# A change to a kernel

A Trainium2 kernel in raw Bass. Each change is traced through the code before it is run; then its result is given, and at the end why.

## The inputs

From the reference program:

~~~python
D_MODEL = 2048
BATCH = 1
SEQ = 256
DEPTH = 1
HEAD_DIM = 128
N_HEADS_DIFF = 6
N_HEADS_MOBA = 4
N_HEADS_DIL = 6
N_SELF_HEADS = N_HEADS_DIFF + N_HEADS_MOBA + N_HEADS_DIL
W_DIFF = N_HEADS_DIFF * HEAD_DIM
W_MOBA = N_HEADS_MOBA * HEAD_DIM
W_DIL = N_HEADS_DIL * HEAD_DIM
MIX_WIDTH = W_DIFF + W_MOBA + W_DIL
DIFF_QK_DIM = HEAD_DIM // 2
Q_BLOCK = 128
MOBA_BLOCK = 256
MOBA_TOPK = 3
MOBA_Q_CHUNK = 64
DIL_PAIRS = ((128, 1), (512, 4), (2048, 16))
DIL_BLOCK = 128
N_BUCKETS = 32
REL_MAX_DIST = 2048
N_MEM = 256
N_MEM_HEADS = 4
MEM_WIDTH = N_MEM_HEADS * HEAD_DIM
D_FF = 5632
CONV_WIDTH = 3
NORM_EPS = 1e-6
NEG_INF = -1e30
MIX_WIDTH_2 = D_MODEL
NSA_HEADS = 8
NSA_KV_HEADS = 2
HEAD_DIM_2 = MIX_WIDTH_2 // 2 // NSA_HEADS
NSA_WIDTH = NSA_HEADS * HEAD_DIM_2
GQA_GROUP = NSA_HEADS // NSA_KV_HEADS
KV_WIDTH = NSA_KV_HEADS * HEAD_DIM_2
ROPE_DIM = HEAD_DIM_2 // 4
ROPE_THETA = 500000.0
CMP_LEN = 32
CMP_STRIDE = 16
CMP_HIDDEN = 2 * HEAD_DIM_2
SEL_LEN = 64
def setup_inputs(seed=0):
    out = dict(first_inputs(seed))
    for name, value in second_inputs(seed + 1).items():
        if name != "x":
            out[name + "_2"] = value
    return out
def setup_inputs(seed=0):
    import zlib
    import numpy as np
    out = dict(_drawn_inputs(seed))
    spreads = {}
    factors = {'g_mix': 2.874,
     'diff_subln': 4.049,
     'g_cross': 8.0,
     'g_mem': 8.0,
     'g_ffn': 3.803,
     'conv_b': 8.0,
     'ff1_pre_g_2': 4.503,
     'ff1_post_g_2': 6.37,
     'mix_pre_g_2': 3.498,
     'mix_post_g_2': 13.6,
     'cmp_pos_k_2': 8.0,
     'nsa_gate_b_2': 50.085,
     'conv_b_2': 3.144,
     'rg_b_a_2': 54.164,
     'rg_b_i_2': 40.398,
     'attn_out_g_2': 27.918,
     'rec_out_g_2': 27.885,
     'ff2_pre_g_2': 22.925,
     'ff2_post_g_2': 37.391,
     'ple_pre_g_2': 34.612,
     'ple_post_g_2': 25.516,
     'cmp_pos_v_2': 6.571}
    for name, (base, spread) in spreads.items():
        noise = np.random.default_rng([zlib.crc32(name.encode()), seed]).standard_normal(out[name].shape)
        drawn = base * np.exp(spread * noise) if base else spread * noise
        out[name] = __import__('jax').numpy.asarray(drawn.astype(out[name].dtype))
    for name, factor in factors.items():
        out[name] = (out[name] * factor).astype(out[name].dtype)
    return out
~~~

## The kernel

This version passes the check below. Parts that the changes do not touch are left out, as marked.

~~~python
import math
from contextlib import ExitStack
import numpy as np
import concourse.bass as bass
from concourse import mybir
F32 = mybir.dt.float32
F32R = mybir.dt.float32r
I32 = mybir.dt.int32
ALU = mybir.AluOpType
ACT = mybir.ActivationFunctionType
AX_X = mybir.AxisListType.X
P = 128
# ... lines 13 to 45 left out
for _name, _cbs, _upc in PHASES:
    PH[_name] = dict(name=_name, u0=_u, c0=_c, cbs=_cbs, upc=_upc)
    _u += LONE_UNITS.get(_name, _cbs * _upc)
# ... lines 49 to 111 left out
    add = np.tile(np.where(dist >= 0, 0.0, NEG), (16, 1))
# ... lines 113 to 116 left out
class Chain:
    def __init__(self, eng, sem):
        self.eng, self.sem, self.n, self.reg = eng, sem, 0, 0
    def tick(self, ins):
        ins.then_inc(self.sem, 1)
        self.n += 1
    def wait(self):
        self.eng.wait_ge(self.sem, self.n + self.reg)
    def __call__(self, ins):
        self.tick(ins)
        self.wait()
# ... lines 128 to 132 left out
def run_blocks(eng, ph, block, chain=None, per=0, peel=0):
# ... lines 134 to 148 left out
def program(nc, a, out):
    with ExitStack() as ctx:
# ... lines 151 to 166 left out
        X = sb("X", "x", [P, DC, T])
# ... lines 168 to 170 left out
        HF = sb("HF", "h", [P, FC * 512])
        HFc = HF[:, :].rearrange("p (c t) -> p c t", t=T)
# ... lines 173 to 175 left out
        S = sb("S", "s", [P, 2688])
        RSTD = sb("RSTD", "rstd", [P, T])
# ... lines 178 to 180 left out
        SM = sb("SM", "sm", [P, 64])
# ... lines 182 to 188 left out
        xs_hi, xs_lo = sem("xs_hi"), sem("xs_lo")
# ... lines 190 to 197 left out
        dve_chain = sem("dve_chain")
# ... lines 199 to 231 left out
        r_ev, r_sig, r_h, y_done = sem("r_ev"), sem("r_sig"), sem("r_h"), sem("y_done")
# ... lines 233 to 237 left out
        YG = HFc[:, 52:68, :]
# ... lines 239 to 271 left out
        N = {n: i for i, n in enumerate(NORMS)}
        PRE = {n: i for i, n in enumerate(["mix", "cross", "ffn", "ff1_pre", "mix_pre", "ff2_pre", "ple_pre"])}
        POOLED = {n: i for i, n in enumerate(n for n in NORMS if n not in PRE and n not in ("attn", "rec"))}
        OPS = [("mix", 16), ("attn1", 13), ("mem", 16), ("cross", 16), ("catt", 4), ("ffn", 16),
               ("ff1", 16), ("mixp", 16), ("nsa", 16), ("ff2", 16), ("p", 1), ("ple", 16), ("pl", 1)]
        FIRST_X = {n: i for i, n in enumerate(["ff1_pre", "mix_pre", "ff2_pre", "ple_pre"])}
        POSTS = {n: i for i, n in enumerate(["final", "ff1_post", "mix_post", "ff2_post", "ple_post"])}
        UNDER = {"final": "down", "ff1_post": "ff1_down", "mix_post": "wo_r", "ff2_post": "ff2_down", "ple_post": "ple_pl"}
        HALF_T1 = {n: i + 1 for i, n in enumerate(["final", "ff1_post", "ff2_post", "ple_post"])}
        SRC = {n: 4 * i for i, n in enumerate(["ffn", "final", "ff1_pre", "mix_pre", "ff2_pre",
                                               "ple_pre"])}
        XS = {}
        n = 0
        for name, k in OPS:
            XS[name] = n
            n += k
        BIAS = 12288
        DSQ = 18432
        bias_t = HF[:, BIAS:BIAS + 6144].rearrange("p (h k) -> p h k", h=16)
        QC = [h if h < 6 else (18 + h - 6 if h < 10 else 30 + h - 10) for h in range(16)]
        KC = [6 + h if h < 6 else (22 + h - 6 if h < 10 else 36 + h - 10) for h in range(16)]
        VC = [12 + h if h < 6 else (26 + h - 6 if h < 10 else 42 + h - 10) for h in range(16)]
        S_sb = [S[:, 0:384], S[:, 384:768]]
        P_sb = [S[:, 768:1152], S[:, 1152:1536]]
        Pn = S[:, 1536:1920]
        PT = [S[:, 1920:2304], S[:, 2304:2688]]
        Qrev = [T2[:, 0, :], T2[:, 1, :]]
        def sq_at(name, g):
            first = (8192 if name == "cross" else 9216 if name == "ple_pre" else 5120) + 1024 * (g - 2)
            return S[:, 1024 * g:1024 * (g + 1)] if g < 2 else HF[:, first:first + 1024]
        Vnat = [T1[:, 0, :], T1[:, 1, :]]
        maps = [(p, c) for p in range(16) for c in range(2 if p < 6 else 1)]
        maps_of = [[m for m, (pp, _) in enumerate(maps) if pp == p] for p in range(16)]
        def score_bank(m):
            return 4 + maps[m][1]
        def turned_v(p):
            return acc[:, 6 if p < 6 else 5, 0:T]
        NMX, SUM, RZ = 0, 16, 32
        NEGLAM, LAMS = 48, 50
        MEMF = 8192
        MKV = 12288 // T
        MQ = MKV + 8
        MV = (MQ + 4) * T
        ZG, ZX, ZY = 20, 21, 29
        OF = 37
        OFF = 53 * T
        CBR = OFF
        CBW = 2112
        NV = CBR + 2 * CBW
        NT = NV + 1024
        NP = NT + 448
        NPT = NP + 800
        NC = NPT + 1024
        NGT = NC + 30 + 256
        NSW = NGT + 850
        assert NSW + 33 <= FC * 512
        POS = nc.alloc_sbuf_tensor_at("POS", [32, T], I32, offset=at["h"] + 4 * NP)
        CBRT = nc.alloc_sbuf_tensor_at("CBRT", [P, 2, CBW], F32R, offset=at["h"] + 4 * CBR)
        def windows_at(c, low):
            return CBRT[:, c, 0:2048].rearrange("p (l x) -> p l x", x=64)[:, :, 32 * low:32 * low + 30]
        nsa_e = [HF[:, NGT + 50:NGT + 850], S[:, 0:800]]
        nsa_s = [HF[:, CBR:CBR + 808], HF[:, CBR + 808:CBR + 1616]]
        nsa_p = [HF[:, NP:NP + 800], S[:, 800:1600]]
        POSF, TURNS, RED = (HF[0:32, NP + T * k:NP + T * (k + 1)] for k in (1, 2, 3))
        ANG = HF[0:32, NP + 4 * T:NP + 6 * T]
        T1f, T2f = (t[:, :, :].rearrange("p c t -> p (c t)") for t in (T1, T2))
        WIN = T2f[:, 0:960]
        CPART = S[0:30, 0:2 * T]
        CSUM = S[0:30, 2 * T:3 * T]
        TRIG = T1f[0:32, 512:1024]
        W2 = [T1f[:, 0:256], T1f[:, 256:512]]
        CHID = [T2f[0:30, 0:T], T2f[0:30, T:2 * T]]
        CHIDT = T2f[:, 512:512 + 120].rearrange("p (c j n) -> p c j n", c=2, j=2)
        T1R = sb("T1R", "t1", [P, 4, T], F32R)
        T2R = sb("T2R", "t2", [P, 4, T], F32R)
        XCH = [(T1R if c < 4 else T2R)[:, c % 4, :] for c in range(8)]
        XCL = [HR[:, c // 2, c % 2, :] for c in XC_LO]
        XC = HFc[:, OF + 8:OF + 16, :]
        LA = HFc[:, ZX:ZX + 8, :]
        IX = HF[:, CBR + 1616:CBR + 3664].rearrange("p (c t) -> p c t", t=T)
# ... lines 352 to 357 stand in the diff
            def load_x(g):
                sp.dma_start(X[:, 4 * g:4 * g + 4, :], a["x"].rearrange("(c p) t -> p c t", p=P)[:, 4 * g:4 * g + 4, :])\
                  .then_inc(x_in[g], 16)
            def load(u, more, src):
                if u >= SLOTS:
                    sp.wait_ge(lo_done, more + (u - SLOTS + 1))
                s = u % SLOTS
                w = src.shape[-1]
                sp.dma_start(raw[:, s, :].rearrange("p (k n) -> p k n", n=w), src).then_inc(raw_full[s], 16)
            def stream(name, col, weight, rows=256, width=NB):
                ph = PH[name]
                def first_pair():
                    for u in range(2 * ph["upc"]):
                        src = weight(u % 2)[u // 2 * rows:(u // 2 + 1) * rows, bass.ds(col(u % 2, 0), width)]
                        load(ph["u0"] + u, 0, src.rearrange("(k p) n -> p k n", p=P))
                def block(c, i):
                    if name in PAIRED and isinstance(i, int) and c < 2:
                        if c == 0:
                            first_pair()
                        return
                    for u in range(ph["upc"]):
                        w, first = weight(c), col(c, i)
                        if name == "w_in" and c == 0 and u < 4:
                            load_x(u)
                        src = w[u * rows:(u + 1) * rows, bass.ds(first, width)]
                        load(ph["u0"] + c * ph["upc"] + u, i * (2 * ph["upc"]),
                             src.rearrange("(k p) n -> p k n", p=P))
                run_blocks(sp, ph, block, peel=1 if name == "w_in" or name in PAIRED else 0)
            def plain(w, first=0):
                return (lambda c, i: i * (2 * NB) + (c * NB + first)), (lambda c: w)
            def pairs(g, u, first_u=0):
                return ((lambda c, i: i * NB + ((c // 2) * NB + (first_u if c % 2 else 0))),
                        (lambda c: u if c % 2 else g))
            stream("w_in", *plain(a["w_in"]))
            for s in range(56):
                cb, r = LATE_COLS[s // 8], s % 8
                load(PH["w_in_b"]["u0"] + s, 0,
                     a["w_in"][256 * r:256 * r + 256, NB * cb:NB * cb + NB].rearrange("(k p) n -> p k n", p=P))
            for s, (c, r) in enumerate(OUT_UNITS):
                load(PH["w_out"]["u0"] + s, 0,
                     a["w_out"][256 * r:256 * r + 256, NB * c:NB * c + NB].rearrange("(k p) n -> p k n", p=P))
            stream("w_ck", *plain(a["w_ckv"]))
            stream("w_cq", *plain(a["w_cq"]))
            stream("w_cv", *plain(a["w_ckv"], NB))
            stream("w_co", *plain(a["w_co"]))
            stream("up", *pairs(a["w_up"], a["w_up"], FF))
            stream("down", *plain(a["w_down"]))
            stream("ff1_up", *pairs(a["ff1_w_gate_2"], a["ff1_w_up_2"]))
            stream("ff1_down", *plain(a["ff1_w_down_2"]))
            stream("in_c", *plain(a["w_in_2"], 1024))
            for s, unit in enumerate(STAGE):
                if unit[0] == "w":
                    _, _, col, u = unit
                    src = a["w_in_2"][256 * u:256 * u + 256, col:col + NB].rearrange("(k p) n -> p k n", p=P)
                elif unit[0] == "c":
                    src = a[("cmp_k_w1_2", "cmp_v_w1_2")[unit[1]]][512 * unit[2]:512 * unit[2] + 512, :]\
                        .rearrange("(l p) n -> p l n", p=P)
                elif unit[0] == "g":
                    src = a["w_in_2"][1024 * unit[1]:1024 * unit[1] + 1024, 2560:2560 + P].rearrange("(k p) n -> p k n", p=P)
                else:
                    src = a[("rg_w_a_2", "rg_w_i_2")[unit[1]]].rearrange("h i j -> i h j")
                load(PH["nsa"]["u0"] + s, 0, src)
            for name, row in (("wo_a", 0), ("wo_r", 1024)):
                for n in range(16):
                    c, u = n // 4, n % 4
                    load(PH[name]["u0"] + n, 0,
                         a["w_out_2"][row + 256 * u:row + 256 * u + 256, NB * c:NB * c + NB]
                         .rearrange("(k p) n -> p k n", p=P))
            stream("ff2_up", *pairs(a["ff2_w_gate_2"], a["ff2_w_up_2"]))
            stream("ff2_down", *plain(a["ff2_w_down_2"]))
            for c in range(3):
                load(PH["ple_p"]["u0"] + c, 0, a["w_ple_proj_2"][:, NB * c:NB * c + NB].rearrange("(k p) n -> p k n", p=P))
            stream("ple_gate", *plain(a["w_ple_gate_2"]))
            stream("ple_gb", *plain(a["w_ple_gate_2"], 2 * NB))
            stream("ple_pl", *plain(a["w_ple_proj_2"], 3 * NB))
            for n, (first, last) in enumerate(OUT_GROUPS):
                sp.wait_ge(out_done, n + 1)
                sp.dma_start(out.rearrange("(c p) t -> p c t", p=P)[:, first:last, :], X[:, first:last, :])\
                  .then_inc(out_stored, 16)
            sp.wait_ge(out_stored, 16 * len(OUT_GROUPS))
        @block.tensor
        def _(pe):
            def stat(name, src, bank=7, wait=True):
# ... lines 441 to 443 left out
                if wait:
# ... lines 445 to 497 left out
            def gemm(name, opr, ready, tiles=4, norm=None, after=None, cross=False, half=None, post=False):
# ... lines 499 to 502 left out
                def block(c, i):
# ... lines 504 to 511 left out
                    for v in range(2 * ph["upc"] if paired else ph["upc"]):
# ... lines 513 to 554 left out
                        if cross and u == 3:
                            pe.wait_ge(acc_free, ph["c0"])
                            stat("cross", colsum, bank=(bank_of(ph["c0"]) + 4) % 8 + 3, wait=False)
# ... lines 558 to 652 left out
            for s, (c, r) in enumerate(OUT_UNITS):
# ... lines 654 to 660 left out
                if s == 25:
                    stat("mem", colsum, wait=False)
# ... lines 663 to 910 left out
            for n in range(16):
# ... lines 912 to 917 left out
                if n == 3:
                    stat("attn", colsum, wait=False)
            for n in range(16):
# ... lines 921 to 926 left out
                if n == 2:
                    pe.wait_ge(var_ready, N["attn"] + 1)
                    stat("rec", colsum, wait=False)
# ... lines 930 to 940 left out
        def _(act):
# ... lines 942 to 1284 left out
            def gate_sigmoid(r):
                act.wait_ge(r_ev, 4 * r + 4)
                gate = IX if r else LA
# ... lines 1288 to 1294 left out
                   .then_inc(xs_hi, 1)
            for s in range(84):
                if s == 80:
                    act.activation(SM[:, 62:63], SM[:, 60:61], ACT.Sigmoid)
                if s in (26, 46):
                    c = 1 if s == 26 else 0
                    act.wait_ge(c_sum, 2 - c)
                    act.activation(CHID[c], CSUM, ACT.Gelu_apprx_tanh).then_inc(c_gelu, 1)
                if s > 0:
                    split(n0 + s + LEAD, 0)
                if s == 2:
                    act.wait_ge(proj_out, 8)
                    for j, w in enumerate((a["cmp_k_w2_2"], a["cmp_v_w2_2"])):
                        act.dma_start(W2[j].rearrange("p (j n) -> p j n", j=2),
                                      w.rearrange("(j p) n -> p j n", p=P)).then_inc(w2_loaded, 16)
                if s in (1, 7):
                    c = 1 if s == 1 else 0
                    act.wait_ge(cb_f, 2 - c)
                    act.activation(windows_at(c, 0), WIN.rearrange("p (l x) -> p l x", x=30), ACT.Copy).then_inc(cb_hi, 1)
                if s == 3:
                    act.wait_ge(sp_e, 1)
                    act.activation(SM[:, SPC[1]:SPC[1] + 8], SM[:, SPC[0]:SPC[0] + 8], ACT.Exp, scale=-1.0)\
                       .then_inc(sp_es, 1)
                    act.wait_ge(ang_ready, 1)
                    act.activation(TRIG, ANG, ACT.Sin).then_inc(trig_ready, 1)
                if s in (25, 45):
                    c = 1 if s == 25 else 0
                    act.wait_ge(units_used, n0 + s + 1)
                    act.activation(CPART[:, 0:T], acc[0:30, 4 + c, T:2 * T], ACT.Copy)
                    act.activation(CPART[:, T:2 * T], acc[32:62, 4 + c, 0:T], ACT.Copy).then_inc(c_parts, 1)
                if s == 49:
                    act.wait_ge(gb_loaded, 16)
                    act.wait_ge(acc_free, g0 + 5)
                    act.activation(HFc[0:24, ZG, :], HFc[0:24, ZG, :], ACT.Sigmoid,
                                   bias=SM[0:24, 56:57]).then_inc(gt_sig, 1)
                if s - 4 in NSTART:
                    n_out(NSTART.index(s - 4))
                if s - 3 in NSTART:
                    n_copy(NSTART.index(s - 3))
                if s in NSTART:
                    n_exp(NSTART.index(s))
                if s in CONV0:
                    act.wait_ge(acc_free, g0 + (6 if s < 60 else 7))
                    for k in CONV0[s]:
                        act.activation(XC[:, k, :], HFc[:, ZX + k, :], ACT.Identity,
                                       scale=v("conv_w_2", 24 + k), bias=v("conv_b_2", k)).then_inc(r_c0, 1)
                if s - 1 in TAPS:
                    k = TAPS[s - 1]
                    act.wait_ge(r_xc, k + 1)
                    act.wait_ge(rope_done, 7)
                    act.activation(XCH[k], XC[:, k, :], ACT.Copy).then_inc(xc_hi, 1)
                if s >= 80:
                    act.wait_ge(units_used, n0 + 80)
                    attn_hi(2 * (s - 80))
                    attn_hi(2 * (s - 80) + 1)
                if s in (81, 83):
                    gate_sigmoid((81, 83).index(s))
                if s == 83:
                    act.wait_ge(units_used, n0 + 83)
                    act.wait_ge(n_of, 8)
                    head_squares(OF, 0)
                    head_squares(OF, 1)
            def rec_hi(c):
                act.activation(OPR[:, c, 0, :], XC[:, c, :], ACT.Copy, scale=v("rec_out_g_2", c)).then_inc(xs_hi, 1)
            ph = PH["wo_a"]
            for n in range(16):
                split(ph["u0"] + n + LEAD, 0)
                if n == 1:
                    zy = HFc[:, ZY:ZY + 8, :]
                    act.wait_ge(acc_free, g0 + 9)
                    act.activation(zy, zy, ACT.Gelu_apprx_tanh).then_inc(r_gel, 1)
                if n == 3:
                    std("attn", 1024)
                if n == 4:
                    act.wait_ge(r_la, 1)
                    act.wait_ge(units_used, n0 + 84)
                    act.activation(A_, LA, ACT.Exp).then_inc(r_a, 1)
                if n == 5:
                    act.wait_ge(r_ix, 1)
                    act.activation(XC, LA, ACT.Tanh, scale=-1.0).then_inc(r_a, 1)
# ... lines 1375 to 1387 stand in the diff
            ph = PH["wo_r"]
            for n in range(16):
                if n < 15:
                    split(ph["u0"] + n + LEAD, 0)
                if n == 2:
                    std("rec", 1024)
            post_squares("mix_post")
            std("mix_post")
            prep(lambda c: X[:, c, :], "ff2_pre_g_2", lambda c: OPR[:, c, 0, :], "ff2_pre", PH["ff2_up"], "ff2_pre")
            ff_up("ff2_up", 2, False, "ff2_pre")
            def early_p(c, i):
                if c == 0:
                    act.dma_start(PF, a["p"].rearrange("(c p) t -> p c t", p=P)).then_inc(p_loaded, 16)
                if c == 1:
                    act.wait_ge(p_loaded, 16)
                    act.activation(OPR[:, P_OP:P_OP + 2, 0, :], PF, ACT.Copy).then_inc(xs_hi, 1)
            gemm("ff2_down", early_p, post="ff2_post")
            act.dma_start(HF[:, 12288:12800].rearrange("p (c t) -> p c t", t=T),
                          a["p"].rearrange("(c p) t -> p c t", p=P)).then_inc(p_loaded, 16)
            split(PH["ple_gate"]["u0"], 0)
            std("ff2_post", bank=post_bank("ff2_post"), factor=0.5)
            proj_copy(0)
            prep(lambda c: X[:, c, :], "ple_pre_g_2", lambda c: OPR[:, c, 0, :], "ple_pre", PH["ple_gate"], "ple_pre")
            act.wait_ge(p_loaded, 32)
            act.activation(HR[:, 8:10, 0, :], HF[:, 12288:12800].rearrange("p (c t) -> p c t", t=T),
                           ACT.Copy).then_inc(xs_hi, 1)
            def sigmoid(c):
                act.wait_ge(pg_pre, c + 1)
                act.activation(HFc[:, 4 * c:4 * c + 4, :], HFc[:, 4 * c:4 * c + 4, :], ACT.Sigmoid).then_inc(pg_sig, 1)
            def scale_y(g):
                act.wait_ge(y_done, g + 1)
                for c in range(4 * g, 4 * g + 4):
                    ins = act.activation(YG[:, c, :], HFc[:, 20 + c, :], ACT.Copy, scale=v("ple_post_g_2", c))
                ins.then_inc(y_scaled, 1)
            ga, gb = PH["ple_gate"], PH["ple_gb"]
            take_two(ga)
            splits(gb, 0, 0, 0, 1)
            std("ple_pre", bank=stat_bank(gb))
            splits(gb, 0, 0, 1, 2)
            sigmoid(0)
            splits(gb, 0, 0, 2, 3)
            sigmoid(1)
            splits(gb, 0, 0, 3)
            take(gb, 0, 0)
            splits(gb, 1, 0, 0, 1)
            sigmoid(2)
            splits(gb, 1, 0, 1, 4)
            scale_y(0)
            splits(gb, 1, 0, 4, 6)
            scale_y(1)
            splits(gb, 1, 0, 6)
            take(gb, 1, 0)
            take_halves(PH["ple_pl"], "ple_post")
            sigmoid(3)
            act.activation(SM[:, 62:63], SM[:, 60:61], ACT.Sqrt)
            post_squares("ple_post")
            std("ple_post", bank=post_bank("ple_post"))
            scale_y(2)
            scale_y(3)
        @block.vector
        def _(dve):
            chain = Chain(dve, dve_chain)
            def bc(ap2, n):
                return ap2.rearrange("p (x t) -> p x t", x=1).to_broadcast([ap2.shape[0], n, T])
            def split(u, i, upc=0):
                s = u % SLOTS
                dve.wait_ge(hi_done, i * (2 * upc) + (u + 1))
                dve.tensor_tensor(wl[:, s, :], raw[:, s, :], wh[:, s, :].bitcast(F32), ALU.subtract)\
                   .then_inc(lo_done, 1)
            def splits(ph, c, i, first=0, end=None):
                for u in range(first, ph["upc"] if end is None else end):
                    n = ph["u0"] + c * ph["upc"] + u + LEAD
                    if n < UNITS:
                        split(n, i, ph["upc"])
            def collect(ph, c, i, dst, tiles=4):
                g = ph["c0"] + c
                dve.wait_ge(t1_full, i * 2 + t1_count(g))
                b = bank_of(g)
                dve.tensor_tensor(dst, acc[:, b:b + tiles, 0:T], T1[:, 0:tiles, :], ALU.add).then_inc(acc_free, 1)
            def collect_half(ph, name, h, dst, done):
# ... lines 1468 to 1619 left out
            def post_norm(y, first, gain, done, before=0):
                def update(g, one=None):
# ... lines 1622 to 1629 left out
                    for c in range(4 * g, 4 * g + 4):
                        ins = dve.scalar_tensor_tensor(T2[:, c % 4, :], y[:, first + c, :], v(gain, c), RSTD[:, :],
                                                       ALU.mult, ALU.mult)
                        chain.tick(ins)
                    chain.wait()
# ... lines 1635 to 1668 left out
            def add_bias(m):
# ... lines 1670 to 1677 left out
                chain.tick(dve.tensor_reduce(SM[:, i:i + 1], s[:, 0:256], AX_X, ALU.max, negate=True))
# ... lines 1679 to 1685 left out
            def normalize(p):
                if p >= 1:
                    dve.wait_ge(a_tp, p)
                for n, m in enumerate(maps_of[p]):
# ... lines 1690 to 1694 left out
                    if n == 0:
                        chain.tick(dve.tensor_scalar(Pn[:, 0:256], e[:, 0:256], r[:, 0:1], None, ALU.mult))
                        ins = dve.tensor_scalar(Pn[:, 256:384], e[:, 256:384], r[:, 1:2], None, ALU.mult)
                        if p < 6:
                            chain(ins)
                    else:
                        chain(dve.tensor_scalar(r, r, SM[:, NEGLAM:NEGLAM + 1], None, ALU.mult))
                        chain.tick(dve.scalar_tensor_tensor(Pn[:, 0:256], e[:, 0:256], r[:, 0:1],
                                                            Pn[:, 0:256], ALU.mult, ALU.add))
                        ins = dve.scalar_tensor_tensor(Pn[:, 256:384], e[:, 256:384], r[:, 1:2],
                                                       Pn[:, 256:384], ALU.mult, ALU.add)
                ins.then_inc(a_pn, 1)
# ... lines 1707 to 1787 left out
            def m_normalize(h):
# ... lines 1789 to 1791 left out
                chain.tick(dve.tensor_scalar(Pm[h][:, 0:T], Pm[h][:, 0:T], r[:, 0:1], None, ALU.mult))
# ... lines 1793 to 1825 left out
            def ff_up(name, f, conv, norm):
                ph = PH[name]
                def taps(j, i, gate, n, between):
                    dve.wait_ge(g_pre, i + n)
                    for t in range(4):
                        dve.wait_ge(g_conv0, i * 4 + (4 * j + t + 1))
                        w = vec[:, bass.ds(i * 4 + (VEC_AT["conv_w"] + FC + 4 * j + t), 1)]
                        chain.tick(dve.scalar_tensor_tensor(SIL[:, t, 1:T], gate[:, t, 0:T - 1], w,
                                                            SIL[:, t, 1:T], ALU.mult, ALU.add))
                    between()
                    chain.wait()
# ... lines 1837 to 1883 left out
            def final_scale(g, one=None):
                for c in range(4 * g, 4 * g + 4) if one is None else (one,):
                    ins = dve.scalar_tensor_tensor(X[:, c, :], X[:, c, :], v("g_final", c), RSTD[:, :],
                                                   ALU.mult, ALU.mult)
                    if c % 4 == 3:
                        ins.then_inc(ssq_src, 1)
                    elif one is not None:
                        ins.then_inc(first_x, 1)
                    else:
                        chain.tick(ins)
# ... lines 1894 to 1901 left out
            def tap(k, back):
                return dve.scalar_tensor_tensor(XC[:, k, back:T], HFc[:, ZX + k, 0:T - back],
                                                v("conv_w_2", 8 * (3 - back) + k), XC[:, k, back:T],
# ... lines 1905 to 1951 left out
            def windows(c):
# ... lines 1953 to 1956 left out
                for g in range(2):
                    for half in range(2):
                        z = HFc[:, 8 + 2 * c + g, :].rearrange("p (i r) -> p r i", r=16)[:, :, half:half + NCMP]
                        pos = v(name, 16 * half, 16).rearrange("p (l x) -> p l x", x=1).to_broadcast([P, 16, NCMP])
                        ins = dve.tensor_tensor(blk[:, 16 * half:16 * half + 16, g, :], z, pos, ALU.add)
                        if g + half == 2:
                            ins.then_inc(cb_f, 1)
                        else:
                            chain.tick(ins)
# ... lines 1966 to 1972 left out
            def n_max(h):
                dve.wait_ge(n_s, h + 1)
                s, m = nsa_s[h % 2], 8 * (h % 2)
                chain.tick(dve.scalar_tensor_tensor(s[:, 0:414], acc[:, 4, 0:414], SCALE, mask, ALU.mult, ALU.add))
                dve.scalar_tensor_tensor(s[:, 416:800], acc[:, 5, 0:384], SCALE, mask[:, 0:384], ALU.mult,
                                         ALU.add).then_inc(n_sb, 1)
                chain.wait()
                dve.wait_ge(n_sb, h + 1)
                for i, (lo, hi) in enumerate(SEG):
                    ins = dve.tensor_reduce(SM[:, m + i:m + i + 1], s[:, lo:hi], AX_X, ALU.max, negate=True)
                    if i < 5:
                        chain.tick(ins)
                ins.then_inc(n_mx, 1)
            def n_weights(h):
# ... lines 1987 to 1997 left out
                for i, (lo, hi) in enumerate(SEG):
                    if i < 2:
                        ins = dve.scalar_tensor_tensor(pn[:, lo:hi], e[:, lo:hi], gz[:, i:i + 1],
                                                       HF[:, NT + 414 + NCMP * i:NT + 414 + NCMP * (i + 1)],
                                                       ALU.mult, ALU.mult)
                    else:
                        ins = dve.tensor_scalar(pn[:, lo:hi], e[:, lo:hi], gz[:, i:i + 1], None, ALU.mult)
                    if i < 5:
                        chain.tick(ins)
                ins.then_inc(n_pn, 1)
# ... lines 2008 to 2012 left out
            def gate_biased(r, pairs):
                for j in pairs:
# ... lines 2015 to 2020 left out
                    dve.tensor_tensor((IX if r else LA)[:, 2 * j:2 * j + 2, :],
# ... lines 2022 to 2024 left out
                dve.wait_ge(xs_hi, XS["nsa"] + c + 1)
                dve.scalar_tensor_tensor(OPR[:, 8 + c, 1, :], HFc[:, OF + c, :], v("attn_out_g_2", c),
                                         OPR[:, 8 + c, 0, :].bitcast(F32), ALU.mult, ALU.subtract)\
                   .then_inc(xs_lo, 1)
            dve.memset(CBRT[:, :, 2048:CBW].bitcast(F32), 0.0).then_inc(cb_zero, 1)
            dve.memset(CBRT[:, :, 0:2048].rearrange("p c (m x) -> p c m x", x=32)[:, :, :, 30:32].bitcast(F32), 0.0)\
               .then_inc(cb_zero, 1)
            dve.wait_ge(proj_out, 8)
            for s in range(84):
                if s in (26, 46):
                    c = 1 if s == 26 else 0
                    dve.wait_ge(c_parts, 2 - c)
                    chain(dve.tensor_tensor(CSUM, acc[0:30, 4 + c, 0:T], CPART[:, 0:T], ALU.add))
                    dve.tensor_tensor(CSUM, CSUM, CPART[:, T:2 * T], ALU.add).then_inc(c_sum, 1)
                if s == 81:
                    gate_biased(0, (3,))
                if s in STAGE_END:
                    evac_stage(STAGE_END[s], s)
                if s == 79:
                    gate_biased(0, (0, 1, 2))
                if s == 51:
                    dve.wait_ge(gt_tp, 1)
                    dve.tensor_copy(HF[:, NGT:NGT + 48], acc[:, 7, 0:48]).then_inc(gt_ready, 1)
                if s - 1 in NSTART:
                    n_weights(NSTART.index(s - 1))
                if s in NSTART:
                    n_max(NSTART.index(s))
                if s > 0:
                    split(n0 + s + LEAD, 0)
                if s == 0:
                    windows(1)
                if s == 1:
                    rotary_angles()
                if s == 2:
                    windows_lo(1)
                if s - 1 in TURNS_OF_ROPE:
                    rotate(*TURNS_OF_ROPE[s - 1])
                if s == 6:
                    windows(0)
                if s == 8:
                    windows_lo(0)
                if s == 16:
                    softplus()
                if s in (28, 40):
                    b = (28, 40).index(s)
                    dve.wait_ge(v_tp, 17 + b)
                    dve.tensor_copy(HF[:, NV + 512 * b:NV + 512 * (b + 1)], acc[:, 7, :]).then_inc(v_nat, 1)
                if s == 47:
                    dve.wait_ge(c_tp, 1)
                    dve.tensor_copy(T2f[:, 512:632], acc[:, 7, 0:120]).then_inc(c_tps, 1)
                if s == 49:
                    dve.wait_ge(c_out, 1)
                    chain(dve.tensor_copy(HF[:, NC:NC + 30], acc[:, 7, 0:30]))
                    dve.tensor_copy(HF[0:NCMP, NC + 30:NC + 286].rearrange("p (g d) -> p g d", g=2),
                                    acc[0:NCMP, 7, P:3 * P].rearrange("p (g d) -> p g d", g=2)).then_inc(c_kv, 1)
                if s in TAPS:
                    k = TAPS[s]
                    dve.wait_ge(r_c0, k + 1)
                    chain(tap(k, 1))
                    chain(tap(k, 2))
                    tap(k, 3).then_inc(r_xc, 1)
                if s - 2 in TAPS:
                    k = TAPS[s - 2]
                    dve.wait_ge(xc_hi, k + 1)
                    dve.tensor_tensor(XCL[k], XC[:, k, :], XCH[k].bitcast(F32), ALU.subtract).then_inc(xc_lo, 1)
                if s == 81:
                    gate_biased(1, (0, 1, 2))
                if s == 82:
                    gate_biased(1, (3,))
                if s >= 81:
                    attn_lo(2 * (s - 81))
                    attn_lo(2 * (s - 81) + 1)
            def recurrence(n):
                if n == 1:
                    dve.wait_ge(r_sig, 1)
                    rate = s_.rearrange("p (c t) -> p c t", t=1).to_broadcast([P, 8, T])
                    dve.tensor_tensor(LA, LA, rate, ALU.mult).then_inc(r_la, 1)
                if n == 2:
                    dve.wait_ge(r_sig, 2)
                    dve.tensor_tensor(IX, IX, XC, ALU.mult).then_inc(r_ix, 1)
# ... lines 2105 to 2127 stand in the diff
                chain(dve.tensor_tensor(S[:, 2048:2560].rearrange("p (c t) -> p c t", t=T), T2[:, 0:2, :],
                                        T2[:, 2:4, :], ALU.add))
                dve.tensor_tensor(S[:, 1024:1280], S[:, 2048:2304], S[:, 2304:2560], ALU.add)\
                   .then_inc(colsum_ready, 1)
            ph = PH["wo_a"]
            for n in range(16):
                if n in (4, 7, 11, 15):
                    c = (4, 7, 11, 15).index(n)
                    dve.wait_ge(units_used, ph["u0"] + 4 * c + 4)
                    dve.tensor_tensor(HFc[:, 4 * c:4 * c + 4, :], shared_tiles(ph["c0"] + c), bc(RSTD[:, :], 4),
                                      ALU.mult).then_inc(acc_free, 1)
                if n == 0:
                    attn_lo(6)
                    attn_lo(7)
                split(ph["u0"] + n + LEAD, 0)
                if n == 0:
                    head_fold(2)
# ... lines 2145 to 2156 stand in the diff
                    if h == 0:
                        dve.wait_ge(half_mm, POSTS["mix_post"] + 1)
                    else:
                        dve.wait_ge(units_used, ph["u0"] + 16)
                    dve.tensor_tensor(t, shared_tiles(ph["c0"] + 3)[:, 2 * h:2 * h + 2, :], bc(RSTDM[:, :], 2), ALU.mult)\
                       .then_inc(acc_free if h else half_c, 1)
                    if h == 0:
                        dve.wait_ge(half_c, 2)
                    else:
                        dve.wait_ge(acc_free, ph["c0"] + 4)
                    dve.tensor_tensor(y, y, t, ALU.add).then_inc(wo_done if h else half_y, 1)
            ph = PH["wo_r"]
            for n in range(16):
                if n == 13:
                    early_fold("mix_post")
                if n % 4 == 3:
                    c = n // 4
                    if c == 3:
                        wo_r_halves(ph)
                    else:
                        dve.wait_ge(units_used, ph["u0"] + n + 1)
                        dve.tensor_tensor(T2[:, :, :], shared_tiles(ph["c0"] + c), bc(RSTDM[:, :], 4), ALU.mult)\
                           .then_inc(acc_free, 1)
                        dve.wait_ge(acc_free, ph["c0"] + c + 1)
                        y = HFc[:, 4 * c:4 * c + 4, :]
# ... lines 2182 to 2189 stand in the diff
            prep_x(XS["ff2"], "ff2_pre_g_2", PH["ff2_up"], "ff2_pre",
                   post_norm(HFc, 0, "mix_post_g_2", ssq_src, SRC["ff2_pre"]))
            ff_up("ff2_up", 2, False, "ff2_pre")
            plain_y = to_y(Y, 0)
            def y_and_p(ph, c, i, halves=None):
                plain_y(ph, c, i, halves)
                if c == 1:
                    dve.wait_ge(xs_hi, XS["p"] + 1)
                    dve.tensor_tensor(OPR[:, P_OP:P_OP + 2, 1, :], PF, OPR[:, P_OP:P_OP + 2, 0, :].bitcast(F32),
                                      ALU.subtract).then_inc(xs_lo, 1)
            gemm("ff2_down", y_and_p, post="ff2_post")
            split(PH["ple_gate"]["u0"], 0)
            rstd("ff2_post")
            prep_x(XS["ple"], "ple_pre_g_2", PH["ple_gate"], "ple_pre",
                   post_norm(Y, 0, "ff2_post_g_2", ssq_src, SRC["ple_pre"]))
            dve.wait_ge(xs_hi, XS["pl"] + 1)
            dve.tensor_tensor(HR[:, 8:10, 1, :], HF[:, 12288:12800].rearrange("p (c t) -> p c t", t=T),
                              HR[:, 8:10, 0, :].bitcast(F32), ALU.subtract).then_inc(xs_lo, 1)
            def gate(c):
                return HFc[:, 4 * c:4 * c + 4, :]
            def proj(c):
                return HFc[:, 20 + 4 * c:24 + 4 * c, :]
            def apply_rstd(c):
                dve.tensor_tensor(gate(c), gate(c), bc(RSTD[:, :], 4), ALU.mult).then_inc(pg_pre, 1)
            def gated(c):
                dve.wait_ge(pg_sig, c + 1)
                dve.tensor_tensor(proj(c), proj(c), gate(c), ALU.mult).then_inc(y_done, 1)
            ga, gb = PH["ple_gate"], PH["ple_gb"]
            collect_two(ga, [gate(0), gate(1)])
            splits(gb, 0, 0, 0, 1)
            collected(ga, 1, 0)
            dve.wait_ge(p_out, 3)
            rstd("ple_pre")
            apply_rstd(0)
            splits(gb, 0, 0, 1, 2)
            apply_rstd(1)
            splits(gb, 0, 0, 2, 3)
            gated(0)
            splits(gb, 0, 0, 3, 4)
            gated(1)
            splits(gb, 0, 0, 4)
            collect(gb, 0, 0, gate(2))
            collected(gb, 0, 0)
            apply_rstd(2)
            splits(gb, 1, 0, 0, 2)
            gated(2)
            splits(gb, 1, 0, 2)
            early_fold("ple_post")
            collect(gb, 1, 0, gate(3))
            collected(gb, 1, 0)
            apply_rstd(3)
            for h in range(2):
                t = T2[:, 2 * h:2 * h + 2, :]
                collect_half(PH["ple_pl"], "ple_post", h, t, acc_free if h else half_c)
                if h == 0:
                    dve.wait_ge(pg_sig, 4)
                    dve.wait_ge(half_c, 3)
                else:
                    collected(PH["ple_pl"], 0, 0)
                dve.tensor_tensor(HFc[:, 32 + 2 * h:34 + 2 * h, :], t, HFc[:, 12 + 2 * h:14 + 2 * h, :], ALU.mult)\
                   .then_inc(y_done if h else half_y, 1)
            rstd("ple_post")
            for n, (first, last) in enumerate(OUT_GROUPS):
                k = last - first
                dve.wait_ge(y_scaled, first // 4 + 1)
                if n >= 1:
                    dve.wait_ge(out_done, n)
                chain(dve.tensor_tensor(T2[:, 0:k, :], YG[:, first:last, :], bc(RSTD[:, :], k), ALU.mult))
                dve.tensor_tensor(X[:, first:last, :], X[:, first:last, :], T2[:, 0:k, :], ALU.add).then_inc(out_done, 1)
        @block.gpsimd
        def _(gp):
            chain = Chain(gp, gp_chain)
            ssq = S[:, 0:1024].rearrange("p (c t) -> p c t", t=T)
            sq = S[:, 1024:2048].rearrange("p (c t) -> p c t", t=T)
            def squares(name, groups, ready, first, step=1):
                n = N[name]
                if n >= 1:
                    gp.wait_ge(var_ready, n)
                for g, src in enumerate(groups):
                    gp.wait_ge(ready, first + step * g)
                    if g == 0:
                        ins = gp.tensor_tensor(ssq, src, src, ALU.mult)
                    else:
                        chain(gp.tensor_tensor(sq, src, src, ALU.mult))
                        ins = gp.tensor_tensor(ssq, ssq, sq, ALU.add)
                    if g + 1 < len(groups):
                        chain(ins)
                ins.then_inc(ssq_done, 1)
# ... lines 2278 to 2315 left out
~~~

## The check

Each version is built for the chip and then run in the instruction-level simulator with its race detector on. The run must end, and the outputs must be finite and agree with the reference within bounds. A version can fail by a data race, a semaphore race, a deadlock, NaN or inf, wrong values, a read of memory that it has not written, or a refusal by the build. The simulator fills memory that was never written with NaN and refuses most reads of bytes that still belong to an earlier tile. The race detector takes semaphore waits and drains, with what follows from them, as order. Queue order serves between TensorE's matmuls and transposes, except in the row-tile case below; on another engine it does not order a compute instruction's write after an earlier compute instruction's read, whatever the distance. It also counts as data races, when nothing orders them, two engines on one PSUM bank and 32-partition quadrant, reads included; two matmuls from different row tiles of one tiling mode into one bank and quadrant; and two Pool instructions in which different Q7 cores both read or both write the same 16 partitions, the cores being counted from each operand's start partition. A wait on an engine's compute instruction covers its earlier compute instructions. Most reads of SBUF or PSUM bytes last written under another tensor's name are refused, padding included.

## Change 1, to the kernel above

~~~diff
--- before.py
+++ after.py
@@ -352,6 +352,7 @@
         A_ = OPF[:, 0:2048].rearrange("p (c t) -> p c t", t=T)
         SPC = [8, 16, 24, 32, 48]
         NSUM = [16, 40]
+        REC_ROWS = {12: (0, 1), 13: (2, 3, 4), 14: (5, 6, 7)}
         block = ctx.enter_context(nc.Block())
         @block.sync
         def _(sp):
@@ -1375,13 +1376,12 @@
                 if n == 6:
                     act.wait_ge(r_a, 2)
                     act.activation(LA, LA, ACT.Exp, scale=2.0).then_inc(r_a, 1)
-                if n == 8:
+                if n == 7:
                     act.wait_ge(r_w, 1)
                     act.activation(XC, LA, ACT.Sqrt).then_inc(r_sw, 1)
-                if n >= 13:
-                    if n == 13:
-                        act.wait_ge(r_h, 1)
-                    for c in ((0, 1, 2), (3, 4, 5), (6, 7))[n - 13]:
+                if n in REC_ROWS:
+                    act.wait_ge(r_h, 1 if n == 12 else 2)
+                    for c in REC_ROWS[n]:
                         rec_hi(c)
                 if n >= 14:
                     head_squares(OF + 8, n - 14)
@@ -2105,23 +2105,18 @@
                 if n == 6:
                     dve.wait_ge(r_a, 3)
                     dve.scalar_tensor_tensor(LA, LA, 1.0, XC, ALU.add, ALU.mult).then_inc(r_w, 1)
-                if n == 9:
+                if n == 7:
                     dve.wait_ge(r_sw, 1)
                     dve.tensor_tensor(IX, IX, XC, ALU.mult).then_inc(r_ix, 1)
                     dve.wait_ge(r_ix, 2)
-                for c in {10: (0, 1, 2, 3), 11: (4, 5, 6, 7)}.get(n, ()):
-                    chain.tick(dve.tensor_tensor_scan(XC[:, c, :], A_[:, c, :], IX[:, c, :], 0.0, ALU.mult, ALU.add))
-                if n == 12:
+                if n in (10, 11):
+                    k = 4 * (n - 10)
                     chain.wait()
                     dve.wait_ge(r_gel, 1)
-                    for k in (0, 4):
-                        y, z = XC[:, k:k + 4, :], HFc[:, ZY + k:ZY + k + 4, :]
-                        ins = dve.tensor_tensor(y, y, z, ALU.mult)
-                        if k == 0:
-                            chain.tick(ins)
-                    ins.then_inc(r_h, 1)
-                    chain.wait()
-                    dve.wait_ge(r_h, 1)
+                    dve.tensor_tensor(XC[:, k:k + 4, :], XC[:, k:k + 4, :], HFc[:, ZY + k:ZY + k + 4, :], ALU.mult)\
+                       .then_inc(r_h, 1)
+                for c in {9: (0, 1, 2, 3), 10: (4, 5, 6, 7)}.get(n, ()):
+                    chain.tick(dve.tensor_tensor_scan(XC[:, c, :], A_[:, c, :], IX[:, c, :], 0.0, ALU.mult, ALU.add))
             def head_fold(done):
                 dve.wait_ge(head_sq, done)
                 chain(dve.tensor_tensor(T2[:, :, :], T2[:, :, :], SSQ4, ALU.add))
@@ -2145,12 +2140,15 @@
                 if n == 3:
                     rstd("attn")
                 recurrence(n)
-                if n >= 13:
-                    for c in ((0, 1, 2), (3, 4, 5), (6, 7))[n - 13]:
+                if n in REC_ROWS:
+                    dve.wait_ge(r_h, 1 if n == 12 else 2)
+                    for c in REC_ROWS[n]:
                         dve.wait_ge(xs_hi, XS["nsa"] + 8 + c + 1)
                         dve.scalar_tensor_tensor(OPR[:, c, 1, :], XC[:, c, :], v("rec_out_g_2", c),
                                                  OPR[:, c, 0, :].bitcast(F32), ALU.mult, ALU.subtract)\
                            .then_inc(xs_lo, 1)
+                if n == 15:
+                    head_fold(4)
             def wo_r_halves(ph):
                 for h in range(2):
                     t, y = T2[:, 2 * h:2 * h + 2, :], HFc[:, 12 + 2 * h:14 + 2 * h, :]
@@ -2182,8 +2180,6 @@
                         dve.tensor_tensor(y, y, T2[:, :, :], ALU.add).then_inc(wo_done, 1)
                 if n < 15:
                     split(ph["u0"] + n + LEAD, 0)
-                if n == 0:
-                    head_fold(4)
                 if n == 2:
                     rstd("rec", RSTDM)
             rstd("mix_post")
~~~

### Trace

1. Hunks in order.
 - Header: adds the dict `REC_ROWS`, 12→(0,1), 13→(2,3,4), 14→(5,6,7).
 - ACT, `wo_a` loop: the `Sqrt` into `XC` goes from n=8 to n=7. The `rec_hi` rows go from n=13..15 to n=12..14, with `r_h` waits of 1 and then 2.
 - DVE `recurrence`: the `IX*XC` multiply goes from n=9 to n=7. The scans go from n=10,11 to n=9,10. The gating multiply is cut into k=0 at n=10 and k=4 at n=11, each with an `r_h` increment.
 - DVE `wo_a` loop: the low halves follow `REC_ROWS`, with new `r_h` waits. `head_fold(4)` is added at n=15.
 - DVE `wo_r` loop: `head_fold(4)` at n=0 is removed.

2. Row coverage. The rows 0,1 | 2,3,4 | 5,6,7 name eight channels once each, in rising order. ACT raises `xs_hi` once per `rec_hi`, and DVE waits for `XS["nsa"] + 8 + c + 1`. For c=0 that is the ninth increment of the nsa span, the first after the eight `attn_hi`. For c=7 it is the sixteenth. Both orders match the counts, and `xs_lo` still gains eight.

3. `Sqrt` at n=7. Could ACT and DVE wait on each other? At n=6 ACT issues `Exp` and raises `r_a` to 3. DVE n=6 waits for 3, writes `LA` and raises `r_w`. At n=7 ACT waits for `r_w` 1, with its split for that unit normally placed first as in the printed loop head. DVE n=7 first evacuates c=1 (`units_used` u0+8), then its split waits for the `hi_done` of ACT's n=7 split, then it waits for `r_sw`. ACT's `r_w` comes from DVE n=6, ahead of all these. The PE units needed for the evacuation depend on splits already issued, by LEAD, whose value is not printed. There is no cycle.

4. Data at n=7. `Sqrt` overwrites `XC`, which DVE's n=6 `scalar_tensor_tensor` read. That instruction carries `r_w`, so the write is ordered after the read. It reads `LA`, written by the same instruction. DVE then reads `XC` after `r_sw`. `IX` was last written at n=2, whose `r_ix` ACT awaited before the Tanh, and `r_a` closes the way back to DVE. `r_ix` reaches 2 and `dve.wait_ge(r_ix, 2)` stays in place, so the scans at n=9 see the finished `IX` and may overwrite `XC`.

5. Scans and multiplies by hand.
 - n=9: scans c=0..3 are ticked. They read `A_`, `IX` and write `XC`. `A_` was finished at `r_a` 1, and DVE had waited for 3.
 - n=10: the multiply block is now ahead of the scans in the text. `chain.wait()` covers the four scans, `r_gel` 1 covers `ZY`, the multiply of rows 0..3 raises `r_h` to 1, then scans 4..7 are issued. Their rows are disjoint from 0..3.
 - n=11: `chain.wait()` covers scans 4..7, and the multiply with k=4 uses rows 4..7 and `r_h` becomes 2. The `.get(11, ())` yields nothing.
 Each multiply thus reads results that a wait has completed. If the scan line had stood first at n=10, the result would also be ordered, only later.

6. Is the first `r_h` enough for ACT at n=12? `A_` is `OPF[:, 0:2048]`, eight chunks of T=256. The definition of `OPR` is left out, but its indexing `[:, c, 0 or 1, :]` makes channel c occupy chunks 2c and 2c+1 of that area, if `OPF` is its flat view. `rec_hi(0)` and `rec_hi(1)` then overwrite `A_` chunks 0 and 2, while the low halves overwrite 1 and 3. Scans 0..3 read exactly these, and they completed before the k=0 multiply that raised `r_h` to 1. Scans 4..7 may still be reading `A_` chunks 4..7 at that time. Those belong to channels 2 and 3, and channel 2 comes at n=13 behind `r_h` 2. Three channels at n=12 would have hit chunk 4, and the table gives two. The DVE writes to chunks 1 and 3 follow its own `chain.wait()` at n=10.

7. Removed waits. The old block ended with `chain.wait()` and `dve.wait_ge(r_h, 1)`, making the product visible to DVE's later reads. DVE now waits for `r_h` 1 at n=12 and 2 at n=13 and 14, ahead of reading `XC`. Row 0 or 1 needs only the first product, and rows 2 and 3 also do. Rows 4..7 need the second and get it. Both increments come from DVE, with `chain.wait()` between them, so value 1 has a single meaning.

8. `head_squares(OF + 8, n - 14)` on ACT at n=14 and 15 reads `XC` rows. It needs all products; ACT has passed `r_h` 2 at n=13. It writes `T2` or `SSQ4` (body left out), last read by DVE in `head_fold(2)`, far before the instruction that carries `r_h`, and a wait on an engine's compute instruction covers its earlier compute instructions.

9. `head_fold(4)` at n=15. Can it block? It waits for `head_sq` 4, raised by ACT at n=15. ACT there needs its split, whose slot needs PE progress within `wo_a`. DVE has already evacuated c=3 and done its own n=15 split. Nothing ACT needs at n=15 lies behind DVE's fold in the printed lines; the bodies of `split` on ACT and `head_squares` are left out.

10. Memory of the fold. It writes `T2`, `S[:, 2048:2560]` and `S[:, 1024:1280]`. The last may be the `colsum` that PE reads in `stat("attn")` at n=3. DVE's `rstd("attn")` at n=3 follows ACT's `std`, which follows that matmul, so the overwrite is ordered. The old read of `S[:, 2048:2560]` by `head_fold(2)` feeds `colsum_ready`, PE, and back through the same path, closing the write-after-read on DVE. `T2` is next written at `wo_r` n=3, after the fold's readers of `T2` were waited by `chain(...)`. Between old and new place there lies only `wo_r`'s first split, which touches `raw`, `wl`, `wh`. The `colsum_ready` count keeps its sequence: attn, rec, mix_post.

11. PE reads of recurrent operands. The `wo_r` matmuls gate on `xs_lo`, whose order and total are unchanged. `wo_a` works on `OPR` 8..15, as `attn_lo` writes there, so early writes to 0..7 meet no reader; the nsa readers were closed by `units_used` n0+84 before the `A_` write. Rows 4..7 rest on the same wait.

12. Legality. No operand changes kind: the multiply is [P,4,T] in SBUF, as each half was before. No allocation grows.

13. Weighing. No fault was met. The riskiest new access is `rec_hi(0)`/`rec_hi(1)` writing over `A_` while scans 4..7 may run; it is closed by the two-row first entry and `act.wait_ge(r_h, 1 if n == 12 else 2)`. What remains is risk in left-out lines, such as another user of `r_h`. The forecast is a pass.

Verdict before the run: it passes the check (chance of passing: 90 in 100).

### Result

The version passed the check. It also gave the right result on a Trainium2 chip.

## Why change 1 passed

A near version failed with a data race:

~~~text
RaceCondition: Single-core race (core 0)
WRITE(OPR_52) without proper synchronization with prior op READ(OPF_53) which is DVE instruction #1724, but this WRITE is only synchronized with DVE instructions through #1723.
Prior Instruction I-23706 : DVE TensorScalarPtr out=[dt.float32@HF_55_set+12544:[[22528, 128], [1, 256]]] in=[dt.float32@OPF_53_set+1024:[[8192, 128], [1, 256]], 0, dt.float32@HF_55_set+16208:[[22528, 128], [1, 256]]] op0=AluOpType.mult reverse0=False op1=AluOpType.add reverse1=False apply_transpose=False is_tensor_scalar_addr=False is_scalar_tensor_tensor=True is_tensor_tensor_scan=True negate_second_output=False  update:S[dve_chain]++1
[cut]
~~~

From that version to this one:

~~~diff
--- before.py
+++ after.py
@@ -353,5 +353,5 @@
         SPC = [8, 16, 24, 32, 48]
         NSUM = [16, 40]
-        REC_ROWS = {12: (0, 1, 2, 3), 13: (4, 5), 14: (6, 7)}
+        REC_ROWS = {12: (0, 1), 13: (2, 3, 4), 14: (5, 6, 7)}
         block = ctx.enter_context(nc.Block())
         @block.sync
~~~

The place most easily broken is the reuse of `A_`, `OPF[:, 0:2048]`. `OPR` shares its bytes: channel c covers chunks 2c and 2c+1 of 256 columns. At n=10 DVE issues the k=0 multiply that raises `r_h` to 1, and only then scans 4..7, which read chunks 4..7. A wait on `r_h` 1 therefore covers scans 0..3 but none of the later ones.

`REC_ROWS = {12: (0, 1), 13: (2, 3, 4), 14: (5, 6, 7)}` keeps n=12 to channels 0 and 1, chunks 0..3. Channel 2 comes at n=13 behind `r_h` 2, whose multiply follows the `chain.wait()` that covers scans 4..7.

The near version had `12: (0, 1, 2, 3)`. Its message names a read of `OPF_53_set+1024`, chunk 4, by a scan, #1724, writing `HF_55_set+12544`: scan c=4. The write to `OPR_52` was synchronized only through #1723, likely the k=0 multiply. The message does not name the writer; likely it is ACT's `rec_hi(2)`, whose high half starts at chunk 4.

The deciding rule, that a wait on an engine's compute instruction covers its earlier compute instructions, comes from the check; the message shows it applied, and that the wait does not cover later ones. This version passed the simulator and gave the right result on the chip; the near version has no chip run shown.

The trace in hindsight. The forecast was right. Step 6 decided it: it placed scans 4..7 after the first `r_h`, mapped them to channels 2 and 3, and found that a third channel at n=12 would hit chunk 4, the chunk in the message. Step 6 guessed that `OPF` is the flat view of `OPR`; the message supports this with a row of 8192 and offset 1024. Steps 8, 9 and 10 rested partly on left-out bodies (`head_squares`, `split`, `stat`, `std`, `rstd`), and step 3 on the unprinted value of `LEAD`; the passing run settles these doubts for this version.

To carry over. When one completion signal is split into two so that writes over a shared buffer start earlier, list which readers of the old bytes are issued before each increment, and let each stage write only the bytes whose readers its wait covers.
